# A change to a kernel

A Trainium2 kernel in raw Bass. Each change is traced through the code before it is run; then its result is given, and at the end why.

## The inputs

From the reference program:

~~~python
D_MODEL = 1024
BATCH = 1
SEQ = 512
DEPTH = 2
HEAD_DIM = 64
ROPE_THETA = 10000.0
NORM_EPS = 1e-6
BLOCK = 128
A_HEADS = 6
IDX_HEADS = 8
IDX_DIM = 64
TOPK_MAX = 256
B_GROUPS = ((128, 1), (512, 4), (2048, 16))
B_HEADS_PER_GROUP = 4
B_HEADS = B_HEADS_PER_GROUP * len(B_GROUPS)
C_HEADS = 8
C_KV_HEADS = 2
C_WINDOW = 128
N_BRANCHES = 3
D_FF = 4 * D_MODEL
IN_WIDTHS = (A_HEADS * HEAD_DIM, HEAD_DIM, HEAD_DIM,
             IDX_HEADS * IDX_DIM, IDX_DIM, IDX_HEADS,
             B_HEADS * HEAD_DIM, B_HEADS * HEAD_DIM, B_HEADS * HEAD_DIM,
             C_HEADS * HEAD_DIM, C_KV_HEADS * HEAD_DIM, C_KV_HEADS * HEAD_DIM,
             N_BRANCHES * D_MODEL)
IN_WIDTH = sum(IN_WIDTHS)
SB_HEADS = 4
MLA_HEADS = 4
RWKV_HEADS = 8
SB_WIDTH = SB_HEADS * HEAD_DIM
MLA_WIDTH = MLA_HEADS * HEAD_DIM
RWKV_WIDTH = RWKV_HEADS * HEAD_DIM
MIX_WIDTH = SB_WIDTH + MLA_WIDTH + RWKV_WIDTH
MLA_Q_LORA = 192
MLA_KV_LORA = 128
MLA_NOPE_DIM = 64
MLA_ROPE_DIM = 32
def setup_inputs(seed=0):
    out = dict(first_inputs(seed))
    for name, value in second_inputs(seed + 1).items():
        if name != "x":
            out[name + "_2"] = value
    return out
def setup_inputs(seed=0):
    import zlib
    import numpy as np
    out = dict(_drawn_inputs(seed))
    spreads = {}
    factors = {'idx_k_norm': 3.262,
     'sinks': 8.0,
     'mla_q_norm_2': 8.0,
     'mla_kv_norm_2': 8.0,
     'rwkv_w2_2': 3.809,
     'rwkv_a0_2': 6.695,
     'rwkv_gn_g_2': 8.0,
     'rwkv_gn_b_2': 8.0,
     'ffn_conv_b_2': 8.0}
    for name, (base, spread) in spreads.items():
        noise = np.random.default_rng([zlib.crc32(name.encode()), seed]).standard_normal(out[name].shape)
        drawn = base * np.exp(spread * noise) if base else spread * noise
        out[name] = __import__('jax').numpy.asarray(drawn.astype(out[name].dtype))
    for name, factor in factors.items():
        out[name] = (out[name] * factor).astype(out[name].dtype)
    return out
~~~

## The kernel

This version passes the check below. Parts that the changes do not touch are left out, as marked.

~~~python
from contextlib import ExitStack
import numpy as np
import concourse.bass as bass
from concourse import mybir
F32 = mybir.dt.float32
F32R = mybir.dt.float32r
I32 = mybir.dt.int32
ALU = mybir.AluOpType
ACT = mybir.ActivationFunctionType
AX_X = mybir.AxisListType.X
P = 128
L = 512
D = 1024
DC = D // P
TB = L // P
DEPTH = 2
HD = 64
# ... lines 18 to 20 left out
FF2 = 2816 // P
# ... lines 22 to 40 left out
P1_ATTN, P1_MLP, P1_IK, P1_SINK, P1_FINAL, P1_NSINK = 0, 8, 16, 17, 25, 40
N_P1 = 33
C1_INV, C1_SIGN, C1_ID, C1_ONE, C1_BLK, C1_CAUSAL, C1_WIN, C1_DIL = 0, 1, 2, 130, 258, 386, 514, 770
C1_DIL16 = C1_DIL + 4 * L
N_C1 = C1_DIL16 + 2 * P
# ... lines 46 to 53 left out
S2_V = N_PROJ2
# ... lines 55 to 62 left out
N_P2 = P2_CB + FF2
P2_OMU = N_P2
(C2_CAUSAL, C2_SBKEEP, C2_SBNEG, C2_TRI, C2_RW, C2_ND, C2_NO, C2_NDT, C2_I4, C2_RESET, C2_COS, C2_SIN) = (
    514, 1026, 1154, 1282, 1410, 1922, 2050, 2178, 2690, 3202, 3714, 4226)
N_C2 = 4738
# ... lines 68 to 70 left out
    def up(self, instruction, by=1):
        instruction.then_inc(self.sem, by)
        self.n += by
        return self.sem, self.base + self.n
class Banks:
    def __init__(self, start=0, count=8):
        self.fills, self.at, self.next, self.count = [start] * 8, {}, 0, count
# ... lines 78 to 81 left out
        self.at[name] = (b, self.fills[b], 0)
    def plan_body(self, names, times):
        at = []
        before = list(self.fills)
# ... lines 86 to 94 left out
def build(nc, d, debug=False, stop=None):
    ctx = ExitStack()
    with ctx:
# ... lines 98 to 102 left out
        def sb(name, shape, dt=F32):
            return ctx.enter_context(nc.sbuf_tensor(name, shape, dt))
        def place(name, at, *shape, dt=F32):
            n = int(np.prod(shape))
            assert at >= 0 and at + n <= ROOM
            return nc.alloc_sbuf_tensor_at(name, [P, *shape], dt, offset=BASE + 4 * at)
        h = place("h", 0, DC, L)
        cst = place("cst", 4096, 4800)
        prm = place("prm", 8896, 200)
        small = place("small", 9096, 64)
        ctx.enter_context(nc.sbuf_tensor("fence", [P, ROOM], F32))
        ps = ctx.enter_context(nc.psum_tensor("ps", [P, 8, L], F32))
        full = [sem(f"bank{b}_full") for b in range(8)]
        read = [sem(f"bank{b}_read") for b in range(8)]
        landed = [sem(f"raw{s}_landed") for s in range(4)]
        loaded = sem("loaded")
# ... lines 119 to 122 left out
        S = {n: sem(n) for n in (
            "rope_arg", "rope_sin", "squared", "root", "normed", "swapped", "roped", "ik_squared", "ik_normed",
            "relued", "iscored", "mask_ready", "row_min", "exped", "den_ready", "scaled", "sink_exped", "pt_kept", "o_kept",
            "gate_kept", "gated", "merged_ready", "h_ready", "hidden_kept", "slab_used",
            "mixed", "w_hi", "w_lo", "sq_used", "u_hi", "u_lo", "m_hi", "m_lo", "down_read", "relu_kept", "hid_sq", "prm_ready", "roots2", "mla_normed", "mla_squared", "kr_ready", "q_kept", "q_ready", "k_ready",
# ... lines 128 to 134 stand in the diff
            nc.gpsimd.sem_clear(range(nums[0], nums[-1] + 1))
            nc.all_engine_barrier()
        ident = cst[:, C1_ID:C1_ID + P]
        ones = cst[:, C1_ONE:C1_ONE + P]
        blk = cst[:, C1_BLK:C1_BLK + P]
        causal = cst[:, C1_CAUSAL:C1_CAUSAL + P]
        u_hi, u_lo = place("u_hi", 9160, DC, L, dt=F32R), place("u_lo", 13256, DC, L, dt=F32R)
# ... lines 142 to 153 left out
        def weight_room(tag, at, raws, width=2048, split_at=None):
# ... lines 155 to 161 left out
        W2 = weight_room("d", 39880, 2)
# ... lines 163 to 167 left out
        def come_ahead(sy):
            for j in range(2):
                sy.sem_inc(landed[j], 16)
        def bank_to_fill(pe, jobs, name, it=None):
            b, n, per = jobs.at[name]
            if per:
                pe.wait_ge(read[b], it * per + (n - 1))
            elif n > 1:
                pe.wait_ge(read[b], n - 1)
            return b
        def bank_filled(eng, jobs, name, it=None):
# ... lines 179 to 181 left out
        def read_of(jobs, name, it=None):
            b, n, per = jobs.at[name]
            return read[b], (it * per + n if per else n)
# ... lines 185 to 191 left out
        def norm_sum(pe, jobs, name, sq):
            b = bank_to_fill(pe, jobs, name)
            for c in range(DC):
                pe.wait_ge(S["squared"], c + 1)
# ... lines 196 to 210 stand in the diff
                nc.gpsimd.tensor_tensor(total, sq[:, 0, :] if c == 1 else total, sq[:, c % sq.shape[1], :], ALU.add)\
# ... lines 212 to 224 stand in the diff
                pe.wait_ge(*last_read)
            for tb in range(TB):
                m = nc.tensor.transpose(RSTD[:, tb * P:(tb + 1) * P], flat[:, tb, :], ident)
            m.then_inc(S["turned"], 1)
        normed = place("normed", 13256, DC, L)
# ... lines 230 to 243 left out
        def wait_low(pe, c):
            pe.wait_ge(S["u_lo_dve" if c % 2 else "u_lo"], c // 2 + 1)
# ... lines 246 to 253 left out
        def norm_apply(dve, gain, r, x, dst=None, lo=False):
# ... lines 255 to 270 left out
            eng.tensor_tensor(u_lo[:, c, :], x[:, c % 4, :], u_hi[:, c, :].bitcast(F32), ALU.subtract).then_inc(S["u_lo"], 1)
# ... lines 272 to 274 left out
        def split_w_hi(act, W, k, count, width=2048):
            raw, hi, lo = W
            nc.scalar.activation(hi[:, k % 2, 0:width], raw[:, k % raw.shape[1], 0:width], ACT.Copy).then_inc(S["w_hi"], 1)
        def split_w_lo(dve, W, k, count, width=2048):
# ... lines 279 to 282 left out
        def product3(out, w_hi, w_lo, x_hi, x_lo, start, stop):
            nc.tensor.matmul(out, w_hi, x_hi, start=start, stop=False)
            nc.tensor.matmul(out, w_hi, x_lo, start=False, stop=False)
            return nc.tensor.matmul(out, w_lo, x_hi, start=False, stop=stop)
        def dense_tile(pe, jobs, name, W, k, half, first_wait=None, it=None, x=None, first=0):
# ... lines 288 to 297 left out
        SLABS = (0, S1_V, S1_V + 3, 2, 3, 4, 13, 1, 5, 6, 7, 8, 9, 10, 11, 12, S1_V + 1, S1_V + 2)
        WA_raw, WA_lo = place("raw_a", 19912, 4, 2048), place("w_lo_a", 19912, 4, 2048, dt=F32R)
        WA_hi = place("w_hi_a", 28104, 3, 2048, dt=F32R)
        AHEAD = 2
        squares8 = place("squares8", 13256, DC, L)
# ... lines 303 to 308 left out
        def next_hi(act, i):
            act.wait_ge(S["ahead"], 16 * (AHEAD + 1))
            nc.scalar.activation(WA_hi[:, i, :], WA_raw[:, i, :], ACT.Copy).then_inc(S["next_hi"], 1)
        def next_lo(dve, i):
# ... lines 313 to 318 stand in the diff
            @block.sync
            def _(sy):
                sy.dma_start(swp[:, 0, :].bitcast(I32), d["pos"]).then_inc(landed[0], 16)
                sy.dma_start(cst[:, 0:C1_ID], d["cst1"][:, 0:C1_ID]).then_inc(landed[0], 16)
                for c in range(DC):
# ... lines 324 to 335 stand in the diff
                m.then_inc(full[b], 1)
                token_turn(pe)
# ... lines 338 to 385 left out
        for layer in range(DEPTH):
# ... lines 387 to 429 left out
                def _(sy, jobs=jobs):
                    come_ahead(sy)
                    for i, k in list(enumerate(SLABS))[AHEAD:]:
                        if i >= 4:
                            b, n, _ = jobs.at[last_of(i - 4)]
                            sy.wait_ge(full[b], n)
                        sy.dma_start(WA_raw[:, i % 4, :], w1_slab(layer, k)[:, 0:2048]).then_inc(landed[i % 4], 16)
# ... lines 437 to 487 left out
                    act.sem_inc(S["w_hi"], AHEAD)
# ... lines 489 to 543 left out
                def _(pool):
                    for c in range(0, DC, 2):
                        low_part(pool, nc.gpsimd, c, S["u_lo"])
                    for i in range(FULL_LO, len(SLABS)):
                        split_a_lo(nc.gpsimd, i, S["slab_lo"])
# ... lines 549 to 662 left out
                def _(sy, jobs=jobs):
                    last_b = max(k for k, unit in enumerate(units) if unit[0] == "B")
                    for e in range(2):
                        bank, n, _ = jobs.at["logits", last_b, 1, e]
                        sy.wait_ge(full[bank], n)
                    fetch_ahead(sy, WC[0], d["w1"], S1_MERGE, SLOT)
# ... lines 669 to 938 left out
                def _(pool):
                    square_adds(pool, sq_sum, four)
# ... lines 941 to 976 left out
                        dve.sem_inc(S["h_ready"], 1)
# ... lines 978 to 983 left out
            close_block()
            HF = FF1 // 2
            hid_hi, hid_lo = place("hid_hi", 17352, HF, L, dt=F32R), place("hid_lo", 25544, HF, L, dt=F32R)
# ... lines 987 to 993 stand in the diff
            before = list(jobs.fills)
            jobs.plan_body([("up", t) for t in range(HF)] + [("down", n) for n in range(DC)], 2)
            per_half = [(jobs.fills[b] - before[b]) // 2 for b in range(8)]
            jobs.plan("sum")
            with nc.Block() as block:
                @block.sync
                def _(sy, jobs=jobs):
                    def fetch(k, j):
                        sy.dma_start(WF[0][:, j, :], d["w1"][bass.ds(layer, 1), bass.ds(k, 1), :, 0:2048]
                                     .rearrange("a b p c -> p (a b c)")).then_inc(landed[j], 16)
                    come_ahead(sy)
                    with sy.Fori(1, NS) as it:
# ... lines 1006 to 1015 stand in the diff
                        pe.sem_inc(full[b], 1)
                        pe.sem_inc(read[b], 1)
                    pe.sem_inc(S["slab_used"], 1)
                    for hf in range(2):
# ... lines 1020 to 1028 left out
                                    m.then_inc(full[b], 1)
                        for t in range(2, HF):
# ... lines 1031 to 1037 stand in the diff
                                t = 2 * k + c
                                pe.wait_ge(S["hidden_kept"], hf * HF + (t + 1))
# ... lines 1040 to 1048 left out
                            if k < HF // 2 - 1:
                                m.then_inc(S["slab_used"], 1)
                    pe.wait_ge(S["w_lo"], 2 * NS)
                    pe.wait_ge(S["hidden_kept"], 2 * HF)
# ... lines 1053 to 1068 stand in the diff
                        eng.wait_ge(S["slab_used"], hf * (HF // 2 - 1) + 1)
                    elif k == -1:
                        for b in range(8):
                            eng.wait_ge(full[b], hf * per_half[b] + before[b])
# ... lines 1073 to 1078 left out
                def _(act, jobs=jobs):
                    act.sem_inc(S["w_hi"], AHEAD)
                    for hf in range(2):
                        def split(k):
                            if AHEAD * (hf == 0) <= k < NS:
                                act.wait_ge(landed[k % 2], hf * (8 * NS) + 16 * (k // 2 + 1))
                                slab_done(act, jobs, k - 2, hf)
                                split_w_hi(act, WF, k, None)
# ... lines 1087 to 1090 left out
                        for t in range(HF):
# ... lines 1092 to 1094 left out
                            act.wait_ge(S["relu_kept"], hf * HF + (t + 1))
                            nc.scalar.activation(hid_hi[:, row(t), :], hid[:, t % 2, :], ACT.Copy).then_inc(S["m_hi"], 1)
                            if t % 2 == 1:
                                split(t // 2 + 2)
# ... lines 1099 to 1107 stand in the diff
                    token_root(act, jobs, "sum")
                @block.gpsimd
                def _(pool):
                    pool.sem_inc(S["w_lo"], AHEAD)
                    for c in range(0, DC, 2):
                        low_part(pool, nc.gpsimd, c, S["u_lo"])
                    for hf in range(2):
                        for k in range(AHEAD * (hf == 0), NS):
# ... lines 1116 to 1126 stand in the diff
                            x = hid[:, t % 2, :]
                            nc.vector.tensor_tensor(x, x, x, ALU.mult).then_inc(S["relu_kept"], 1)
                            dve.wait_ge(S["m_hi"], hf * HF + (t + 1))
                            nc.vector.tensor_tensor(hid_lo[:, row(t), :], x, hid_hi[:, row(t), :].bitcast(F32), ALU.subtract)\
# ... lines 1131 to 1139 stand in the diff
                            if hf == 1:
                                dve.wait_ge(*read_of(jobs, ("down", n), hf))
# ... lines 1142 to 1168 stand in the diff
        ckv = place("ckv", IN2 + 4096, L)[:, :]
        krs = place("krs", IN2 + 4608, L)[:, :]
        rw_in = place("rw_in", IN2 + 5120, 14, L)
        rr, rk, rv = (rw_in[:, PAIRS * i:PAIRS * (i + 1), :] for i in range(3))
# ... lines 1173 to 1180 stand in the diff
        sc2 = place("sc2", 22472, 6, L)
# ... lines 1182 to 1187 left out
        before = place("before", 15304, PAIRS, L)[:, :, :]
        ZO = {0: 0, 1: 512, 3: 896, 2: 1024}
        zs = [place(f"zs{i}", 26568 + 1280 * i, 1280)[:, :] for i in range(2)]
# ... lines 1191 to 1198 stand in the diff
            WDAD, GD2 = T2_RW + 12, T2_RW + 13
# ... lines 1200 to 1213 left out
                    jobs.plan(("kk", KK_AT.index(n)))
# ... lines 1215 to 1237 stand in the diff
                            sy.dma_start(mla_w[:, :], d["w2"][bass.ds(layer, 1), S2_MLA, :, 0:2048].rearrange("a p c -> p (a c)"))\
                              .then_inc(landed[3], 16)
                    sy.wait_ge(landed[3], 16)
                @block.tensor
                def _(pe, jobs=jobs):
                    for n, t in enumerate(TILES):
# ... lines 1244 to 1246 left out
                        ns = (0, 1) if n == 0 else (n,) if n > 1 else ()
# ... lines 1248 to 1254 stand in the diff
                                m = product3(ps[:, b, :], w_hi, w_lo, u_hi[:, c, :], u_lo[:, c, :], c == 0, c == DC - 1)
# ... lines 1256 to 1293 left out
                def _(act, jobs=jobs):
                    def split(i):
                        if i <= len(SLABS):
                            act.wait_ge(landed[i % 3], 16 * (i // 3 + 1))
                            if i >= 2:
# ... lines 1299 to 1308 stand in the diff
                        if t < T2_RW:
                            dst = [sbqk[:, 0, :], sbqk[:, 1, :], sbqk[:, 2, :], sbqk[:, 3, :], cq[:, 0, :], cq[:, 1, :],
                                   ckv, krs][t]
                            nc.scalar.activation(dst, ps[:, b, :], ACT.Copy).then_inc(read[b], 1)
# ... lines 1313 to 1344 left out
                        if n in KKROOT_AT:
                            p = KKROOT_AT.index(n)
                            act.wait_ge(*read_of(jobs, ("kk", p)))
                            nc.scalar.activation(alpha[:, p, :], alpha[:, p, :], ACT.Sqrt).then_inc(S["kk_root"], 1)
                    for tb in range(TB):
                        b = bank_filled(act, jobs, ("v", tb))
# ... lines 1351 to 1360 stand in the diff
                                                ALU.subtract).then_inc(S["slab_lo"], 1)
                @block.vector
# ... lines 1363 to 1373 stand in the diff
                    sn = cst[64:96, C2_SIN:C2_SIN + L]
                    for n, t in enumerate(TILES):
# ... lines 1376 to 1593 left out
                        nc.gpsimd.tensor_copy(mk[64:96, hd, :], cq[64:96, 1, :]).then_inc(S["k_ready"], 1)
# ... lines 1595 to 1722 left out
            AFTER = {"p2": ("ip2", ALU.add), "mt": ("q2", ALU.subtract), "m2": ("im2", ALU.add)}
# ... lines 1724 to 1951 left out
            with nc.Block() as block:
                @block.sync
                def _(sy, jobs=jobs):
                    b, n, _ = jobs.at["y", NCH - 3]
                    sy.wait_ge(full[b], n)
                    fetch_ahead(sy, W2[0], d["w2"], S2_WO, 2048)
# ... lines 1958 to 2032 left out
                def _(dve, jobs=jobs):
# ... lines 2034 to 2043 left out
                    for g in range(NR + 1):
                        for s in range(len(SOLVE)):
                            if g < NR:
# ... lines 2047 to 2055 left out
                                for res, *_ in SOLVE[s]:
                                    if res in AFTER:
                                        dst, op = AFTER[res]
# ... lines 2059 to 2079 left out
            hid2_hi, hid2_lo = place("hid2_hi", 17352, FF2, L, dt=F32R), place("hid2_lo", 28616, FF2, L, dt=F32R)
            cv2, ge = place("cv2", 52168, L)[:, :], place("ge", 52680, L)[:, :]
            WO_hi, WO_lo = place("wo_hi", 17352, 4, 2048, dt=F32R), place("wo_lo", 25544, 4, 2048, dt=F32R)
            WO_raw = place("wo_raw", 25544, 4, 2048)
# ... lines 2084 to 2090 stand in the diff
            N_RING = FF2 + FF2 // 2
            ROUNDS = 5
            HEAD = FF2 - 4 * ROUNDS
# ... lines 2094 to 2113 left out
            def ln_pe(pe, name, tok, src, ready, first):
                b = bank_to_fill(pe, jobs, name)
                for c in range(DC):
                    pe.wait_ge(ready, first + c + 1)
                    m = nc.tensor.matmul(ps[:, b, tok], ones, src[:, c, tok], start=(c == 0), stop=(c == DC - 1))
                m.then_inc(full[b], 1)
# ... lines 2120 to 2127 left out
            def ln_root(act, name, tok, room):
                act.wait_ge(*read_of(jobs, name))
                nc.scalar.activation(room[0][:, tok], room[0][:, tok], ACT.Sqrt).then_inc(S["root"], 1)
            def ln_shift(act, i, tok, bias, split):
                for c in range(DC):
                    act.wait_ge(S["normed"], DC * i + c + 1)
                    if split:
                        nc.scalar.activation(u_hi[:, c, tok], h[:, c, tok], ACT.Identity, bias=prm_col(bias + c))\
                          .then_inc(S["u_hi"], 1)
                        act.wait_ge(S["u_hi"], DC * i + c + 1)
                    nc.scalar.activation(h[:, c, tok], h[:, c, tok], ACT.Identity, bias=prm_col(bias + c)).then_inc(S["ln_out"], 1)
# ... lines 2139 to 2144 left out
            def ln_variance(dve, name, tok, room):
                b = bank_filled(dve, jobs, name)
                nc.vector.tensor_scalar(room[0][:, tok], ps[:, b, tok], 1.0 / D, 1e-5, ALU.mult, ALU.add).then_inc(read[b], 1)
            def ln_apply(dve, i, tok, room, gain, own):
                dve.wait_ge(S["root"], i + 1)
                dve.wait_ge(*own.up(nc.vector.reciprocal(room[0][:, tok], room[0][:, tok])))
                for c in range(DC):
                    nc.vector.scalar_tensor_tensor(h[:, c, tok], h[:, c, tok], prm_col(gain + c), room[0][:, tok], ALU.mult, ALU.mult)\
                      .then_inc(S["normed"], 1)
# ... lines 2154 to 2159 left out
            with nc.Block() as block:
                @block.sync
                def _(sy, jobs=jobs):
# ... lines 2163 to 2170 left out
                    for j in range(2):
                        sy.wait_ge(S["w_lo"], j + 1)
                        sy.dma_start(W2[0][:, j, :], d["w2"][bass.ds(layer, 1), S2_UP + j, :, 0:2048].rearrange("a p c -> p (a c)"))\
                          .then_inc(landed[j], 16)
                    with sy.Fori(1, N_RING // 2) as it:
                        for j in range(2):
                            sy.wait_ge(S["w_lo"], it * 2 + (N_LO + j - 1))
# ... lines 2178 to 2183 stand in the diff
                        pe.sem_inc(full[b], 1)
                        pe.sem_inc(read[b], 1)
# ... lines 2186 to 2229 left out
                    with pe.Fori(0, ROUNDS) as it:
                        for j in range(4):
# ... lines 2232 to 2238 stand in the diff
                            t = 2 * k + c
                            pe.wait_ge(S["hidden_kept"], t + 2)
                            for n in range(DC):
                                b = jobs.at["down", n][0]
                                if t == 0:
                                    bank_to_fill(pe, jobs, ("down", n))
                                f = slice(n * P, (n + 1) * P)
                                m = product3(ps[:, b, :], w_hi[:, c, f], w_lo[:, c, f], hid2_hi[:, t, :], hid2_lo[:, t, :],
# ... lines 2247 to 2260 stand in the diff
                    for k in range(4):
                        act.wait_ge(landed[k], 16)
                        src = W2[0][:, k, :] if k < 2 else WO_raw[:, k, :]
                        nc.scalar.activation(WO_hi[:, k, :], src, ACT.Copy).then_inc(S["w_hi"], 1)
# ... lines 2265 to 2290 left out
                    for g in range(FF2 + 2, N_RING):
# ... lines 2292 to 2300 stand in the diff
                    added = Signal(S["added"])
                    def add(acc, src, ready, first, chunks, tok):
                        for c in chunks:
                            pool.wait_ge(ready, first + c + 1)
                            if c > 1:
                                pool.wait_ge(S["added"], added.n)
                            added.up(nc.gpsimd.tensor_tensor(acc[:, tok], src[:, 0, tok] if c == 1 else acc[:, tok], src[:, c, tok],
                                                             ALU.add))
# ... lines 2309 to 2319 left out
                    def rest(k):
                        pool.wait_ge(S["m_hi"], k + 1)
                        nc.gpsimd.tensor_tensor(at(hid2_lo, k), ge, at(hid2_hi, k).bitcast(F32), ALU.subtract)\
                          .then_inc(S["hidden_kept"], 1)
                    for k in range(HEAD):
                        rest(k)
# ... lines 2326 to 2331 stand in the diff
                    def wo_lo(k):
                        dve.wait_ge(S["w_hi"], k + 1)
                        src = W2[0][:, k, :] if k < 2 else WO_raw[:, k, :]
                        nc.vector.tensor_tensor(WO_lo[:, k, :], src, WO_hi[:, k, :].bitcast(F32), ALU.subtract).then_inc(S["w_lo"], 1)
# ... lines 2336 to 2340 left out
                        dve.sem_inc(S["h_ready"], 1)
# ... lines 2342 to 2383 left out
                            pair(("conv", j), ("up", j), it * 4 + (j + HEAD), it, j)
# ... lines 2385 to 2404 stand in the diff
    w = w[:, cols]
    k, n = w.shape
# ... lines 2407 to 2491 left out
    for i, on in enumerate((a < b, a <= b) * 2):
# ... lines 2493 to 2513 left out
    prm = np.zeros((DEPTH, P, N_P1), np.float32)
# ... lines 2515 to 2525 left out
    prm = np.zeros((DEPTH, P, N_P2), np.float32)
    for l in range(DEPTH):
        for n, at in (("rwkv_mu", P2_MU), ("rwkv_w0", P2_W0), ("rwkv_a0", P2_A0), ("rwkv_k_k", P2_KK), ("rwkv_k_a", P2_KA),
                      ("rwkv_r_k", P2_RK), ("rwkv_gn_g", P2_GNG), ("rwkv_gn_b", P2_GNB), ("mla_kv_norm", P2_KVN),
                      ("ln1_g", P2_LN1G), ("ln1_b", P2_LN1B), ("ln2_g", P2_LN2G), ("ln2_b", P2_LN2B),
                      ("ffn_conv_w", P2_CW), ("ffn_conv_b", P2_CB)):
# ... lines 2532 to 2550 left out
~~~

## The check

Each version is built for the chip and then run in the instruction-level simulator with its race detector on. The run must end, and the outputs must be finite and agree with the reference within bounds. A version can fail by a data race, a semaphore race, a deadlock, NaN or inf, wrong values, a read of memory that it has not written, or a refusal by the build. The simulator fills memory that was never written with NaN and refuses most reads of bytes that still belong to an earlier tile.

## Change 1, to the kernel above

~~~diff
--- before.py
+++ after.py
@@ -128,7 +128,7 @@
             "sb_exp", "sb_abs", "sb_soft", "sb_masked", "sb_arg", "sb_weight", "centered", "shifted", "act_act", "gelu", "lora_in",
             "wa_ready", "kk_sq", "kk_root", "decayed", "chunk_in", "expanded", "first_masked", "sq_plus", "nd_ready",
             "solved", "alpha_in", "ahead", "rv", "ln_out", "scaled_in", "state_ready",
-            "lora_landed", "slab_lo", "kept_exp", "factored", "biased", "weighed", "spread", "turned", "next_hi", "next_lo", "scanned", "added", "u_lo_dve")}
+            "lora_landed", "slab_lo", "kept_exp", "factored", "biased", "weighed", "spread", "turned", "next_hi", "next_lo", "kept_prm", "scanned", "added", "u_lo_dve")}
         def close_block():
             nums = [s.num for s in sems]
             assert nums == list(range(nums[0], nums[0] + len(nums)))
@@ -196,15 +196,15 @@
                 m = nc.tensor.matmul(ps[:, b, :], ones, sq[:, c % 4, :], start=(c == 0), stop=(c == DC - 1))
                 m.then_inc(full[b] if c == DC - 1 else S["sq_used"], 1)
         RSTD = ps[:, 7, :]
-        by_token = small[:, 44:44 + TB]
-        flat = place("flat", 19400, TB, P)
+        token_cols = small[:, 44:44 + TB]
+        flat = place("flat", 10696, TB, P)
         def token_sum(pe, b, c, sq):
             for tb in range(TB):
                 m = nc.tensor.matmul(ps[:, b, 2 * tb:2 * tb + 2], sq[:, tb * P:(tb + 1) * P], ones[:, 0:2],
                                      start=(c == 0 and tb == 0), stop=(c == DC - 1), skip_group_check=True)
             return m
-        def square_adds(pool, total, sq):
-            for c in range(1, DC - 1):
+        def square_adds(pool, total, sq, count=DC - 1):
+            for c in range(1, count):
                 pool.wait_ge(S["squared"], c + 1)
                 if c > 1:
                     pool.wait_ge(S["sq_used"], c - 1)
@@ -212,13 +212,13 @@
                   .then_inc(S["sq_used"], 1)
         def token_root(act, jobs, name):
             act.wait_ge(*read_of(jobs, name))
-            nc.scalar.activation(by_token, by_token, ACT.Sqrt).then_inc(S["root"], 1)
-        def token_inverse(dve, jobs, name, own):
+            nc.scalar.activation(token_cols, token_cols, ACT.Sqrt).then_inc(S["root"], 1)
+        def token_inverse(dve, jobs, name, own, roots=1, eps=1e-6):
             b = bank_filled(dve, jobs, name)
-            nc.vector.tensor_scalar(by_token, ps[:, b, 0:2 * TB:2], 1.0 / D, 1e-6, ALU.mult, ALU.add).then_inc(read[b], 1)
-            dve.wait_ge(S["root"], 1)
-            dve.wait_ge(*own.up(nc.vector.reciprocal(by_token, by_token)))
-            nc.vector.tensor_copy(flat[:, :, :], by_token.unsqueeze(2).to_broadcast([P, TB, P])).then_inc(S["spread"], 1)
+            nc.vector.tensor_scalar(token_cols, ps[:, b, 0:2 * TB:2], 1.0 / D, eps, ALU.mult, ALU.add).then_inc(read[b], 1)
+            dve.wait_ge(S["root"], roots)
+            dve.wait_ge(*own.up(nc.vector.reciprocal(token_cols, token_cols)))
+            nc.vector.tensor_copy(flat[:, :, :], token_cols.unsqueeze(2).to_broadcast([P, TB, P])).then_inc(S["spread"], 1)
         def token_turn(pe, last_read=None):
             pe.wait_ge(S["spread"], 1)
             if last_read is not None:
@@ -313,6 +313,26 @@
             dve.wait_ge(S["next_hi"], i + 1)
             nc.vector.tensor_tensor(WA_lo[:, i, :], WA_raw[:, i, :], WA_hi[:, i, :].bitcast(F32), ALU.subtract)\
               .then_inc(S["next_lo"], 1)
+        SLABS2 = (10, 2, 3, 6, 7, 4, 5, 8, 9, 0, 1)
+        WP_raw, WP_lo = place("raw_p", 17352, 3, 2048), place("w_lo_p", 17352, 3, 2048, dt=F32R)
+        WP_hi = place("w_hi_p", 23496, 2, 2048, dt=F32R)
+        NORM_GAIN, NORM_SHIFT = 48, 56
+        def fetch_next2(sy, layer, room):
+            sy.wait_ge(S["kept_prm"], 1)
+            sy.dma_start(prm[:, 0:N_P2], d["prm2"][layer:layer + 1].rearrange("a p c -> p (a c)")).then_inc(S["ahead"], 16)
+            sy.wait_ge(*room)
+            for i in range(AHEAD):
+                sy.dma_start(WP_raw[:, i, :], d["w2"][layer:layer + 1, SLABS2[i], :, 0:2048].rearrange("a p c -> p (a c)"))\
+                  .then_inc(S["ahead"], 16)
+        def next_hi2(act, i):
+            act.wait_ge(S["ahead"], 16 * (AHEAD + 1))
+            nc.scalar.activation(WP_hi[:, i, :], WP_raw[:, i, :], ACT.Copy).then_inc(S["next_hi"], 1)
+        def next_lo2(dve, i):
+            dve.wait_ge(S["next_hi"], i + 1)
+            nc.vector.tensor_tensor(WP_lo[:, i, :], WP_raw[:, i, :], WP_hi[:, i, :].bitcast(F32), ALU.subtract)\
+              .then_inc(S["next_lo"], 1)
+        def last_in(jobs, bank):
+            return max((n, name) for name, (b, n, _) in jobs.at.items() if b == bank)[1]
         jobs = Banks()
         jobs.plan("sum")
         with nc.Block() as block:
@@ -324,12 +344,12 @@
                     sy.dma_start(h[:, c, :], d["x"][c]).then_inc(loaded, 16)
                 sy.dma_start(cst[:, C1_ID:C1_CAUSAL], d["cst1"][:, C1_ID:C1_CAUSAL]).then_inc(landed[1], 16)
                 fetch_next(sy, 0)
-                sy.dma_start(cst[:, C1_CAUSAL:N_C1], d["cst1"][:, C1_CAUSAL:N_C1]).then_inc(landed[1], 16)
-                sy.wait_ge(landed[1], 32)
+                sy.dma_start(cst[:, C1_CAUSAL:N_C1], d["cst1"][:, C1_CAUSAL:N_C1]).then_inc(landed[2], 16)
+                sy.wait_ge(landed[2], 16)
             @block.tensor
             def _(pe, jobs=jobs):
                 b = bank_to_fill(pe, jobs, "sum")
-                pe.wait_ge(landed[1], 32)
+                pe.wait_ge(landed[1], 16)
                 for c in range(DC):
                     pe.wait_ge(S["squared"], c + 1)
                     m = token_sum(pe, b, c, squares8[:, c, :])
@@ -987,7 +1007,7 @@
             hid = place("hid", 33736, 2, L)
             NS = HF
             sq_sum = hid[:, 0, :]
-            LATE = 4
+            LATE = 4 if layer < DEPTH - 1 else 12
             def row(t):
                 return (t + LATE) % HF
             jobs = Banks(start=1)
@@ -1006,10 +1026,15 @@
                         for j in range(2):
                             sy.wait_ge(S["w_lo"], it * 2 + (j - 1))
                             fetch(it * 2 + (S1_UP + j), j)
+                    room = S["slab_used"], 1 + (HF // 2 - 1) + 5
                     if layer < DEPTH - 1:
                         sy.wait_ge(S["normed"], DC)
-                        sy.wait_ge(S["slab_used"], 1 + (HF // 2 - 1) + 5)
+                        sy.wait_ge(*room)
                         fetch_next(sy, layer + 1)
+                    else:
+                        for c in (slice(0, C1_ID), slice(C2_CAUSAL, N_C2)):
+                            sy.dma_start(cst[:, c], d["cst2"][:, c]).then_inc(loaded, 16)
+                        fetch_next2(sy, 0, room)
                 @block.tensor
                 def _(pe, jobs=jobs):
                     for b in range(8):
@@ -1031,7 +1056,7 @@
                             if t % 2 == 0:
                                 pe.wait_ge(S["w_lo"], hf * NS + (t // 2 + 1))
                             dense_tile(pe, jobs, ("up", t), WF, t // 2, t % 2, it=hf)
-                        for k in range(HF // 2 - LATE // 2 * hf):
+                        for k in range(HF // 2 - hf):
                             pe.wait_ge(S["w_lo"], hf * NS + (HF // 2 + k + 1))
                             w_hi, w_lo = (w[:, k % 2, :].rearrange("p (k c) -> p k c", c=D) for w in WF[1:])
                             for c in range(2):
@@ -1053,16 +1078,18 @@
                     for n in range(DC):
                         b = jobs.at["down", n][0]
                         f = slice(n * P, (n + 1) * P)
-                        for t in range(HF - LATE, HF):
+                        for t in range(HF - 2, HF):
                             w_hi, w_lo = (w[:, t // 2 % 2, :].rearrange("p (k c) -> p k c", c=D) for w in WF[1:])
                             m = product3(ps[:, b, :], w_hi[:, t % 2, f], w_lo[:, t % 2, f], hid_hi[:, row(t), :], hid_lo[:, row(t), :],
                                          False, t == HF - 1)
                         m.then_inc(full[b], 1)
                     b = bank_to_fill(pe, jobs, "sum")
-                    pe.wait_ge(S["sq_used"], DC - 2)
+                    pe.wait_ge(S["sq_used"], DC - 3)
                     token_sum(pe, b, 0, sq_sum)
-                    pe.wait_ge(S["squared"], DC)
-                    token_sum(pe, b, DC - 1, squares8[:, DC - 1, :]).then_inc(full[b], 1)
+                    for c in (DC - 2, DC - 1):
+                        pe.wait_ge(S["squared"], c + 1)
+                        m = token_sum(pe, b, c, squares8[:, c, :])
+                    m.then_inc(full[b], 1)
                     token_turn(pe, read_of(jobs, ("down", 7), 1))
                 def slab_done(eng, jobs, k, hf):
                     if k == -2:
@@ -1099,9 +1126,8 @@
                         for k in range(HF // 2 + 2, NS):
                             split(k)
                     nc.scalar.activation(small[:, 40:41], ones[:, 0:1], ACT.Sqrt)
-                    if layer < DEPTH - 1:
-                        for i in range(AHEAD):
-                            next_hi(act, i)
+                    for i in range(AHEAD):
+                        (next_hi if layer < DEPTH - 1 else next_hi2)(act, i)
                     for c in range(DC):
                         act.wait_ge(S["h_ready"], c + 1)
                         nc.scalar.activation(squares8[:, c, :], h[:, c, :], ACT.Square).then_inc(S["squared"], 1)
@@ -1116,11 +1142,24 @@
                             pool.wait_ge(S["w_hi"], hf * NS + (k + 1))
                             nc.gpsimd.tensor_tensor(WF[2][:, k % 2, :], WF[0][:, k % 2, :], WF[1][:, k % 2, :].bitcast(F32),
                                                     ALU.subtract).then_inc(S["w_lo"], 1)
-                    square_adds(pool, sq_sum, squares8)
+                    if layer == DEPTH - 1:
+                        nc.gpsimd.memset(small[:, NORM_SHIFT:NORM_SHIFT + DC], 0.0)
+                        pool.wait_ge(loaded, 32)
+                        for c in (C2_RW, C2_RW + P, C2_ND, C2_NO, C2_NDT):
+                            nc.gpsimd.tensor_copy(cst[HD:P, c:c + HD], cst[HD:P, c + HD:c + P])
+                        i4 = cst[:, C2_I4:C2_I4 + 512].rearrange("p (k b c) -> p k b c", b=2, c=HD)
+                        nc.gpsimd.tensor_copy(i4[0:HD, :, 1, :], i4[0:HD, :, 0, :])
+                        nc.gpsimd.tensor_copy(i4[HD:P, :, 0, :], i4[HD:P, :, 1, :]).then_inc(S["k_ready"], 1)
+                    square_adds(pool, sq_sum, squares8, DC - 2)
+                    if layer == DEPTH - 1:
+                        pool.wait_ge(S["k_ready"], 1)
                 @block.vector
                 def _(dve, jobs=jobs):
                     dve.sem_inc(S["hid_sq"], 2)
                     apply_and_low(dve, P1_MLP)
+                    if layer == DEPTH - 1:
+                        nc.vector.tensor_copy(small[:, NORM_GAIN:NORM_GAIN + DC], prm[:, P1_FINAL:P1_FINAL + DC])\
+                          .then_inc(S["kept_prm"], 1)
                     for hf in range(2):
                         for t in range(HF):
                             dve.wait_ge(*read_of(jobs, ("up", t), hf))
@@ -1131,9 +1170,9 @@
                               .then_inc(S["hidden_kept"], 1)
                             dve.wait_ge(S["hidden_kept"], hf * HF + (t + 1))
                             dve.sem_inc(S["hid_sq"], 1)
-                        if hf == 1 and layer < DEPTH - 1:
+                        if hf == 1:
                             for i in range(AHEAD):
-                                next_lo(dve, i)
+                                (next_lo if layer < DEPTH - 1 else next_lo2)(dve, i)
                         for n in range(DC):
                             b = bank_filled(dve, jobs, ("down", n), hf)
                             nc.vector.tensor_tensor(h[:, n, :], h[:, n, :], ps[:, b, :], ALU.add).then_inc(read[b], 1)
@@ -1142,27 +1181,6 @@
                                 dve.sem_inc(S["h_ready"], 1)
                     token_inverse(dve, jobs, "sum", Signal(dve_own))
             close_block()
-        with nc.Block() as block:
-            @block.sync
-            def _(sy):
-                for c in (slice(0, C1_ID), slice(C2_CAUSAL, N_C2)):
-                    sy.dma_start(cst[:, c], d["cst2"][:, c]).then_inc(loaded, 16)
-                sy.wait_ge(loaded, 32)
-            @block.gpsimd
-            def _(pool):
-                pool.wait_ge(loaded, 32)
-                for c in (C2_RW, C2_RW + P, C2_ND, C2_NO, C2_NDT):
-                    nc.gpsimd.tensor_copy(cst[HD:P, c:c + HD], cst[HD:P, c + HD:c + P])
-                i4 = cst[:, C2_I4:C2_I4 + 512].rearrange("p (k b c) -> p k b c", b=2, c=HD)
-                nc.gpsimd.tensor_copy(i4[0:HD, :, 1, :], i4[0:HD, :, 0, :])
-                nc.gpsimd.tensor_copy(i4[HD:P, :, 0, :], i4[HD:P, :, 1, :]).then_inc(S["k_ready"], 1)
-                pool.wait_ge(S["k_ready"], 1)
-            @block.vector
-            def _(dve):
-                for c in range(DC):
-                    nc.vector.scalar_tensor_tensor(h[:, c, :], h[:, c, :], prm[:, P1_FINAL + c:P1_FINAL + c + 1], RSTD,
-                                                   ALU.mult, ALU.mult).then_inc(S["normed"], 1)
-        close_block()
         IN2 = ROOM - 12288
         sbqk, sbv = place("sbqk", IN2, 4, L), place("sbv", IN2 + 2048, TB, SB_HEADS * HD)
         cq = place("cq", IN2 + 3072, 2, L)
@@ -1173,8 +1191,6 @@
         wdad, gd = rw_in[:, 12, :], rw_in[:, 13, :]
         mla_w = place("mla_w", IN2 - 2048, 2048)
         o2_hi, o2_lo = u_hi, u_lo
-        WP_raw, WP_lo = place("raw_p", 17352, 3, 2048), place("w_lo_p", 17352, 3, 2048, dt=F32R)
-        WP_hi = place("w_hi_p", 23496, 2, 2048, dt=F32R)
         asig, wsig = place("asig", 29640, PAIRS, L), place("wsig", 31688, PAIRS, L)
         mq, mk = place("mq", 17352, MLA_HEADS, L), place("mk", 19400, MLA_HEADS, L)
         mv = place("mv", 21448, TB, MLA_HEADS * HD)
@@ -1191,8 +1207,14 @@
         sp = [place(f"sp{i}", 29128 + 1280 * i, 1280)[:, :] for i in range(2)]
         def prm_col(c):
             return prm[:, c:c + 1]
+        def apply_kept(c):
+            nc.vector.scalar_tensor_tensor(h[:, c, :], h[:, c, :], small[:, NORM_GAIN + c:NORM_GAIN + c + 1], RSTD,
+                                           ALU.mult, ALU.mult).then_inc(S["normed"], 1)
+        def shifted_low(eng, ops, c, done):
+            eng.wait_ge(S["ln_out"], c + 1)
+            ops.tensor_tensor(u_lo[:, c, :], h[:, c, :], u_hi[:, c, :].bitcast(F32), ALU.subtract).then_inc(done, 1)
         for layer in range(DEPTH):
-            SLABS = (10, 2, 3, 6, 7, 4, 5, 8, 9, 0, 1)
+            SLABS = SLABS2
             TILES = [2 * k + half for k in SLABS for half in range(2)]
             AT = {t: n for n, t in enumerate(TILES)}
             MIXED = {t: i for i, t in enumerate(t for t in TILES if t >= T2_RW)}
@@ -1215,23 +1237,20 @@
             for tb in range(TB):
                 jobs.plan(("v", tb))
             def slab_ready(pe, i):
-                if i < 2:
-                    pe.wait_ge(S["w_lo"], i + 1)
-                else:
+                if i >= AHEAD:
                     pe.wait_ge(S["slab_lo"], i - 1)
             with nc.Block() as block:
                 @block.sync
                 def _(sy, jobs=jobs):
-                    sy.dma_start(prm[:, 0:N_P2], d["prm2"][bass.ds(layer, 1)].rearrange("a p c -> p (a c)"))\
-                      .then_inc(loaded, 16)
-                    for i, k in enumerate((*SLABS, S2_V)):
+                    come_ahead(sy)
+                    for i, k in list(enumerate((*SLABS, S2_V)))[AHEAD:]:
                         if i >= 3:
                             b, n, _ = jobs.at["t", TILES[2 * (i - 3) + 1]]
                             sy.wait_ge(full[b], n)
                         sy.dma_start(WP_raw[:, i % 3, :],
                                      d["w2"][bass.ds(layer, 1), k, :, 0:2048].rearrange("a p c -> p (a c)"))\
                           .then_inc(landed[i % 3], 16)
-                        if i == 1:
+                        if i == 2:
                             sy.dma_start(lora, d["w2"][bass.ds(layer, 1), S2_LORA, :, 0:1024].rearrange("a p c -> p (a c)"))\
                               .then_inc(S["lora_landed"], 16)
                         if i == 3:
@@ -1248,7 +1267,7 @@
                         bs = [bank_to_fill(pe, jobs, ("t", TILES[x])) for x in ns]
                         for c in range(DC):
                             if n == 0:
-                                pe.wait_ge(S["u_lo"], c + 1)
+                                wait_low(pe, c)
                             for b, x in zip(bs, ns):
                                 w_hi, w_lo = (w.rearrange("p (k c) -> p k c", c=256)[:, c, x % 2 * P:(x % 2 + 1) * P]
                                               for w in (WP_hi[:, i % 2, :], WP_lo[:, i % 3, :]))
@@ -1299,10 +1318,13 @@
                                 b, n, _ = jobs.at["t", TILES[2 * (i - 2) + 1]]
                                 act.wait_ge(full[b], n)
                             nc.scalar.activation(WP_hi[:, i % 2, :], WP_raw[:, i % 3, :], ACT.Copy).then_inc(S["w_hi"], 1)
+                    act.sem_inc(S["w_hi"], AHEAD)
                     for c in range(DC):
-                        nc.scalar.activation(u_hi[:, c, :], h[:, c, :], ACT.Copy).then_inc(S["u_hi"], 1)
-                        if c in (0, 3):
-                            split(int(c == 3))
+                        act.wait_ge(S["normed"], c + 1)
+                        for dst, done in ((u_hi, "u_hi"), (h, "ln_out")):
+                            nc.scalar.activation(dst[:, c, :], h[:, c, :], ACT.Identity,
+                                                 bias=small[:, NORM_SHIFT + c:NORM_SHIFT + c + 1]).then_inc(S[done], 1)
+                            act.wait_ge(S["u_hi"], c + 1)
                     act.wait_ge(S["prm_ready"], 1)
                     for n, t in enumerate(TILES):
                         b = bank_filled(act, jobs, ("t", t))
@@ -1351,10 +1373,8 @@
                         nc.scalar.activation(sbv[:, tb, :], ps[:, b, 0:256], ACT.Copy).then_inc(read[b], 1)
                 @block.gpsimd
                 def _(pool):
-                    for c in range(DC):
-                        pool.wait_ge(S["u_hi"], c + 1)
-                        nc.gpsimd.tensor_tensor(u_lo[:, c, :], h[:, c, :], u_hi[:, c, :].bitcast(F32), ALU.subtract)\
-                          .then_inc(S["u_lo"], 1)
+                    for c in range(0, DC, 2):
+                        shifted_low(pool, nc.gpsimd, c, S["u_lo"])
                     for i in range(2, len(SLABS) + 1):
                         pool.wait_ge(S["w_hi"], i + 1)
                         nc.gpsimd.tensor_tensor(WP_lo[:, i % 3, :], WP_raw[:, i % 3, :], WP_hi[:, i % 2, :].bitcast(F32),
@@ -1363,11 +1383,11 @@
                 def _(dve, jobs=jobs):
                     own = Signal(dve_own)
                     chain = lambda i: dve.wait_ge(*own.up(i))
-                    for i in range(2):
-                        dve.wait_ge(S["w_hi"], i + 1)
-                        nc.vector.tensor_tensor(WP_lo[:, i, :], WP_raw[:, i, :], WP_hi[:, i, :].bitcast(F32), ALU.subtract)\
-                          .then_inc(S["w_lo"], 1)
-                    dve.wait_ge(loaded, 16)
+                    for c in range(DC):
+                        apply_kept(c)
+                        if c % 2 == 0 and c > 0:
+                            shifted_low(dve, nc.vector, c - 1, S["u_lo_dve"])
+                    shifted_low(dve, nc.vector, DC - 1, S["u_lo_dve"])
                     nc.vector.tensor_scalar(prm[:, P2_OMU:P2_OMU + 14], prm[:, P2_MU:P2_MU + 14], -1.0, 1.0,
                                             ALU.mult, ALU.add).then_inc(S["prm_ready"], 1)
                     cs = cst[64:96, C2_COS:C2_COS + L]
@@ -2084,7 +2104,8 @@
             NT = L // 2
             TOK = [slice(0, NT), slice(NT, L)]
             ln1_room = [place(n, at, *shape) for n, at, shape in (("nrm1", 33736, (L,)), ("nx1", 34248, (L,)), ("lsq1", 34760, (DC, L)))]
-            ln2_room = [place(n, at, *shape) for n, at, shape in (("nrm2", 17352, (L,)), ("nx2", 17864, (L,)), ("lsq2", 18376, (DC, L)))]
+            hsum2, ln2_room = place("hsum2", 9160, L)[:, :], [None, place("nx2", 9672, L), squares8]
+            EARLY = 6
             hsum, qsum = place("hsum", 38856, L)[:, :], place("qsum", 39368, L)[:, :]
             N_LO = 4
             LO_POOL = 5
@@ -2178,6 +2199,8 @@
                             fetch(it * 2 + (S2_UP + j), j)
                     sy.wait_ge(S["w_lo"], N_LO + N_RING - 2)
                     fetch(S2_UP + N_RING - 1, 0)
+                    if layer < DEPTH - 1:
+                        fetch_next2(sy, layer + 1, (S["slab_used"], 4))
                 @block.tensor
                 def _(pe, jobs=jobs):
                     for b in range(8):
@@ -2232,7 +2255,7 @@
                             pe.wait_ge(S["w_lo"], it * 4 + (N_LO + HEAD + j + 1))
                             dense_tile(pe, jobs, ("conv", j), W2, j, 0, it=it)
                             dense_tile(pe, jobs, ("up", j), W2, j, 1, it=it)
-                    for k in range(FF2 // 2):
+                    for k in range(FF2 // 2 - 1):
                         pe.wait_ge(S["w_lo"], N_LO + FF2 + k + 1)
                         w_hi, w_lo = (w[:, k % 2, :].rearrange("p (k c) -> p k c", c=D) for w in W2[1:])
                         for c in range(2):
@@ -2247,14 +2270,30 @@
                                              t == 0, t == FF2 - 1)
                                 if t == FF2 - 1:
                                     m.then_inc(full[b], 1)
-                        if k < FF2 // 2 - 1:
-                            m.then_inc(S["slab_used"], 1)
+                        m.then_inc(S["slab_used"], 1)
+                    pe.wait_ge(S["w_lo"], N_LO + N_RING)
+                    pe.wait_ge(S["hidden_kept"], FF2 + 1)
+                    w_hi, w_lo = (w[:, (FF2 // 2 - 1) % 2, :].rearrange("p (k c) -> p k c", c=D) for w in W2[1:])
+                    for n in range(DC):
+                        b = jobs.at["down", n][0]
+                        f = slice(n * P, (n + 1) * P)
+                        for c in range(2):
+                            t = FF2 - 2 + c
+                            m = product3(ps[:, b, :], w_hi[:, c, f], w_lo[:, c, f], hid2_hi[:, t, :], hid2_lo[:, t, :], False, c == 1)
+                        m.then_inc(full[b], 1)
                     b = bank_to_fill(pe, jobs, "mean2")
+                    pe.wait_ge(S["added"], 3 * (DC - 1) + EARLY - 1)
+                    nc.tensor.matmul(ps[:, b, :], ones, hsum2, start=True, stop=False)
+                    for c in range(EARLY, DC):
+                        pe.wait_ge(*read_of(jobs, ("down", c)))
+                        m = nc.tensor.matmul(ps[:, b, :], ones, h[:, c, :], start=False, stop=(c == DC - 1))
+                    m.then_inc(full[b], 1)
+                    b = bank_to_fill(pe, jobs, "var2")
                     for c in range(DC):
-                        pe.wait_ge(*read_of(jobs, ("down", c)))
-                        m = nc.tensor.matmul(ps[:, b, :], ones, h[:, c, :], start=(c == 0), stop=(c == DC - 1))
+                        pe.wait_ge(S["squared"], 2 * DC + c + 1)
+                        m = token_sum(pe, b, c, squares8[:, c, :])
                     m.then_inc(full[b], 1)
-                    ln_pe(pe, "var2", slice(0, L), ln2_room[2], S["squared"], 2 * DC)
+                    token_turn(pe, read_of(jobs, last_in(jobs, 7)))
                 @block.scalar
                 def _(act, jobs=jobs):
                     act.sem_inc(S["gelu"], 1)
@@ -2292,9 +2331,13 @@
                         act.wait_ge(landed[g % 2], 16 * (g // 2 + 2))
                         act.wait_ge(S["slab_used"], g - FF2 - 1)
                         split_w_hi(act, W2, g, None)
+                    nc.scalar.activation(small[:, 40:41], ones[:, 0:1], ACT.Sqrt)
+                    if layer < DEPTH - 1:
+                        act.wait_ge(S["slab_used"], FF2 // 2 - 1)
+                        for i in range(AHEAD):
+                            next_hi2(act, i)
                     ln_squares(act, 2, slice(0, L), ln2_room)
-                    ln_root(act, "var2", slice(0, L), ln2_room)
-                    ln_shift(act, 2, slice(0, L), P2_LN2B, False)
+                    token_root(act, jobs, "var2")
                 @block.gpsimd
                 def _(pool, jobs=jobs):
                     pool.sem_inc(S["hidden_kept"], 1)
@@ -2326,6 +2369,7 @@
                     with pool.Fori(0, ROUNDS) as it:
                         for j in range(4):
                             rest(it * 4 + (j + HEAD))
+                    add(hsum2, h, S["h_ready"], 2 * DC, range(1, EARLY), slice(0, L))
                 @block.vector
                 def _(dve, jobs=jobs):
                     own = Signal(dve_own)
@@ -2385,20 +2429,34 @@
                     own.n += FF2
                     for g in range(FF2 + 2, N_RING):
                         split_w_lo(dve, W2, g, N_LO + g + 1)
+                    nc.vector.tensor_copy(small[:, NORM_GAIN:NORM_GAIN + 2 * DC], prm[:, P2_LN2G:P2_LN2G + 2 * DC])\
+                      .then_inc(S["kept_prm"], 1)
                     for n in range(DC):
                         b = bank_filled(dve, jobs, ("down", n))
                         nc.vector.scalar_tensor_tensor(h[:, n, :], h[:, n, :], ALPHA, ps[:, b, :], ALU.mult, ALU.add)\
                           .then_inc(read[b], 1)
-                    for n in range(DC):
                         dve.wait_ge(*read_of(jobs, ("down", n)))
+                        dve.sem_inc(S["h_ready"], 1)
+                        if n in (1, 3) and layer < DEPTH - 1:
+                            next_lo2(dve, n // 2)
                     ln_center(dve, "mean2", slice(0, L), ln2_room)
-                    ln_variance(dve, "var2", slice(0, L), ln2_room)
-                    ln_apply(dve, 2, slice(0, L), ln2_room, P2_LN2G, own)
+                    token_inverse(dve, jobs, "var2", own, 3, 1e-5)
             close_block()
         with nc.Block() as block:
+            @block.vector
+            def _(dve):
+                for c in range(DC):
+                    apply_kept(c)
+            @block.scalar
+            def _(act):
+                for c in range(DC):
+                    act.wait_ge(S["normed"], c + 1)
+                    nc.scalar.activation(h[:, c, :], h[:, c, :], ACT.Identity, bias=small[:, NORM_SHIFT + c:NORM_SHIFT + c + 1])\
+                      .then_inc(S["ln_out"], 1)
             @block.sync
             def _(sy):
                 for c in range(DC):
+                    sy.wait_ge(S["ln_out"], c + 1)
                     sy.dma_start(d["out"][c], h[:, c, :]).then_inc(stored, 16)
                 sy.wait_ge(stored, 16 * DC)
 def _slabs(w, cols):
~~~

### Trace

1. Hunks in order.
- A new semaphore `kept_prm`.
- `by_token` becomes `token_cols`, and `flat` moves from 19400 to 10696.
- `square_adds` and `token_inverse` gain parameters.
- `SLABS2`, `WP_*`, `fetch_next2`, `next_hi2`, `next_lo2` and `last_in` are added.
- Start block: the last cst1 piece moves to `landed[2]`.
- MLP block: `LATE` is 12 in the last layer, with cst2, prm2 and slab prefetch, a down loop one longer, the last pair held back, and sums over 6+2 chunks.
- The standalone final-norm block is removed.
- Second stack: the first block takes slabs 0 and 1 ready-made and applies gain and shift from `small` 48..63.
- FFN block: prefetch, early mean sum, per-token variance.
- Last block: norm, shift, store.

2. Start block. `landed[1]` now gets one increment of 16, for columns C1_ID to C1_CAUSAL, and PE waits for 16. PE reads `ones` and `ident`, both inside that piece. `landed[2]` has one DMA and its own wait for 16. No count is shared by two DMAs.

3. `flat` at 10696. `u_hi` starts at 9160, so 10696 is exactly row 3, ending at 11208. In the MLP block it is written after DVE has consumed every "down" bank of half 1. PE completes matmuls in program order, so the "up" reads of `u_hi` are over. In the attention merge block the use of `u_hi` is in left-out lines.

4. `small` has 64 columns. `token_cols` is 44..47, gain is 48..55, shift is 56..63. The Sqrt scratch is column 40. Nothing overlaps. Gain is written by DVE and shift by the pool `memset` before the block closes, and both are read in the next block. For later layers one copy of 16 columns from `P2_LN2G` fills both, which requires `P2_LN2B = P2_LN2G + 8`; the definitions are left out.

5. cst2 over cst in the last MLP block. The DMAs touch columns 0:2 and 514:4738; the block's PE and ACT use `ident` 2..129 and `ones` 130..257. Pool waits `loaded` 32, the full count of two DMAs, before its copies. prm2 waits `kept_prm`, which DVE raises after `apply_and_low` has read the MLP gains and after the final gain is copied. Closed by `sy.wait_ge(S["kept_prm"], 1)`.

6. Geometry of the MLP rooms. `hid_hi` is at 17352 and `hid_lo` at 25544; the difference is 8192 = 16*512, so HF = 16, and `hid_lo` ends at 33736 where `hid` starts. `WP_raw[0]` is 17352..19400, which is `hid_hi` rows 0..3. `WP_raw[1]` is 19400..21448, which is rows 4..7. `WP_hi[0:2]` is 23496..27592, which is `hid_hi` rows 12..15 and `hid_lo` rows 0..3.

7. Which t sits in those rows? With `LATE` = 12, `row(t) = (t + 12) % 16`. t=0..3 give rows 12..15, t=4 gives row 0, t=9 gives row 5, t=10 gives row 6, t=11 gives row 7, t=15 gives row 11. So `WP_raw[0]` covers t=4..7, `WP_raw[1]` covers t=8..11, and `WP_hi` covers t=0..3 in hi and t=4..7 in lo.

8. What does the room wait guarantee? `room = S["slab_used"], 1 + (HF // 2 - 1) + 5` = 13. Increments: 1 at the start; half 0 gives 7 (k=0..6, by `if k < HF // 2 - 1`); half 1 now runs k=0..6, one each. The value 13 is reached after half 1's k=0..4, that is t=0..9. The matmuls of k=5 read `hid_hi` for t=10 and 11, rows 6 and 7, at 20424..21448. `fetch_next2` issues `WP_raw[1]` with no wait beyond `room`.

9. Does another wait on the sync queue cover k=5? The last fetch of the `Fori(1, NS)` loop waits `w_lo` 30 at it=15, j=1. That is the split of local slab 13, which reuses the slot of slab 11, down k=3. This is weaker than 13. `kept_prm` comes early in the block. The cst2 DMAs use `loaded`, which sync does not wait on. Nothing there reaches k=5.

10. Could the PE be ahead for another reason? PE's own k=5 wait is on `w_lo` 16+8+5+1 = 30 and `hidden_kept`, neither tied to the prefetch. When `slab_used` turns 13, k=5 still has 2*8*3 = 48 matmuls to issue, reading rows 6 and 7 for all eight banks. ACT may even write these rows around then, since only `hidden_kept` up to t=9 is implied. The lines of the product inside the k loop are left out, but ACT writes `hid_hi[:, row(t), :]` and the printed tail reads `row(t)`, so the data for t=10 and 11 can only be there.

11. Cross-check with the old prefetch. `WA_raw[0:2]` is 19912..24008, rows 5..12; with `LATE` = 4 these are t=1..8, done within k=0..4. So 13 is right for `fetch_next`. For the new room the last needed t is 11, in k=5, which would be 14. The second-stack call uses rows 0..7 = t=0..7 with `slab_used` 4, k=0..3, and is exact. The finding concerns only the last MLP layer.

12. Remaining MLP counts. `square_adds(..., DC - 2)` gives 5 increments and PE waits `DC - 3` = 5; chunks 6 and 7 are then added. The tail t=14,15 uses slot 7 % 2 = 1. `ahead` reaches 16*3 = 48, matching the wait in `next_hi2`. ACT's `WP_hi` write covers only t=0..7, finished by 13.

13. FFN block. `added` is 21 + 5 = 26 and PE waits 3*7 + 6 - 1 = 26. `hidden_kept` is 1 + 22, and PE waits FF2 + 1 = 23. `next_hi2` waits `slab_used` 10, so t=0..19 are finished; `WP_hi` spans `hid2_hi` rows 12..19. `hsum2`, `nx2` and `flat` occupy separate rows of `u_hi`.

14. Final block. `apply_kept` raises `normed`, ACT waits it per chunk, sync waits `ln_out` per chunk. Each store is ordered.

15. Weighing. The unordered pair is the DMA write of `WP_raw[1]` against PE reads of `hid_hi` rows 6 and 7 in the last MLP layer, half 1, k=5. It exists on every schedule, and the earlier blocks show nothing that fails sooner. The Trainium skill's DMA page, "DMA: Bandwidth & Descriptors", says ordering comes from semaphore waits, and the wait is one slab short. The forecast is a data race, with corrupted values as its consequence.

Verdict before the run: it fails with a data race (chance of passing: 5 in 100).

### Result

The version failed with a data race.

~~~text
RaceCondition: Single-core race (core 0)
WRITE(raw_p_87) without proper synchronization with prior op READ(hid_hi_11911) which is PE instruction #7779, but this WRITE is only synchronized with PE instructions through #7758. The current op is SDMA packets on HWDGE queue of SP (qSPDynamicHW) engines 0,1,2,3,4,5,6,7,8,9,10,11,12,13,14,15 (#158 on engine 0).
Prior Instruction I-13509 :  PE Matmult out=[dt.float32@ps_set+3072:[[4096, 128], [1, 512]]] in=[dt.float32r@hid_hi_11911_set+3072:[[8192, 128], [1, 512]], dt.float32r@w_lo_f_77_set+2816:[[4096, 128], [1, 128]]] start_tensor_calc=False stop_tensor_calc=False tile_size=(128, 128) tile_position=(0, 0) 
Current Instruction I-11956 :  SP DMACopy out=[dt.float32@raw_p_87_set+2048:[[6144, 128], [1, 2048]]] in=[dt.float32@in_w2_set+557056:[[2176, 128], [1, 2048]]] queue=qSPDynamicHW mode=Copy oob_is_err=True cce_op=AluOpType.bypass single_packet=False ant_dge_precooked=True  update:S[ahead]+=16
~~~

## Trying a fix

Steps 8 and 10 found this fault: the write is `WP_raw[1]` (`raw_p_87` +2048); the read is `hid_hi` +3072, row 6, t=10, k=5, n=6. PE #7779 is 21 matmuls past #7758, seven products of three, so 13 ends exactly at k=4.

~~~diff
--- before.py
+++ after.py
@@ -1027,5 +1027,5 @@
                             sy.wait_ge(S["w_lo"], it * 2 + (j - 1))
                             fetch(it * 2 + (S1_UP + j), j)
-                    room = S["slab_used"], 1 + (HF // 2 - 1) + 5
+                    room = S["slab_used"], 1 + (HF // 2 - 1) + (5 if layer < DEPTH - 1 else 6)
                     if layer < DEPTH - 1:
                         sy.wait_ge(S["normed"], DC)
~~~

In the last layer the wait becomes 14, reached after k=5, so rows 0 to 7 are free before either slab lands. Half 1 raises 15 in all, and neither k=5 nor k=6 depends on the prefetch, so no deadlock follows. The earlier layers keep 13 and the second stack's 4 covers its rows. The remaining risk is a second fault in the rewritten norms, whose helpers are partly left out. Chance of passing: 77 in 100.

The patched version failed with a data race.

~~~text
RaceCondition: Serialization hazard (Pool instruction with Q7 core 4 reading SBUF partitions 64-79 then Pool instruction with Q7 core 0 reading SBUF partitions 64-79): the earlier instruction is Pool instruction #273 and engine Pool is only synchronized with Pool instructions through #271 when the current instruction issues; two Q7 cores both reading, or both writing, the same 16 SBUF partitions at the same time can corrupt data and hang the Pool engine (seen on trn2 hardware). Make the Pool engine wait for the earlier instruction's completion before it issues the current one.
Earlier instruction:
I-14030 :  PL TensorTensor wait:S[w_hi]>=32 out=[dt.float32r@w_lo_f_77_set+2048:[[4096, 128], [1, 2048]]] in=[dt.float32@raw_f_75_set+2048:[[4096, 128], [1, 2048]], dt.float32@w_hi_f_76_set+2048:[[4096, 128], [1, 2048]]] op=AluOpType.subtract  update:S[w_lo]++1
Current instruction:
[cut]
~~~

### A second try, on top of the first

The first fault is gone; another that it hid now shows. Pool #273 is the split that raises `w_lo` to 32, whose core 4 reads partitions 64-79. The current instruction is cut; likely it is the first `cst[HD:P]` copy, which starts at partition 64, so core 0 reads them. The change moved the copies here from a block of their own, behind a barrier, and waits only for `loaded`. `w_lo` counts 2 + 14 + 16 = 2 * NS, so a wait for that covers #273. Two neighbours have the same slip: the `memset` of all partitions has no wait before the copies, and `square_adds` runs before the `k_ready` wait. The wait moves ahead of both, with the `memset` after the copies, where its cores match `square_adds`.

~~~diff
--- before.py
+++ after.py
@@ -1144,5 +1144,5 @@
                                                     ALU.subtract).then_inc(S["w_lo"], 1)
                     if layer == DEPTH - 1:
-                        nc.gpsimd.memset(small[:, NORM_SHIFT:NORM_SHIFT + DC], 0.0)
+                        pool.wait_ge(S["w_lo"], 2 * NS)
                         pool.wait_ge(loaded, 32)
                         for c in (C2_RW, C2_RW + P, C2_ND, C2_NO, C2_NDT):
@@ -1151,7 +1151,7 @@
                         nc.gpsimd.tensor_copy(i4[0:HD, :, 1, :], i4[0:HD, :, 0, :])
                         nc.gpsimd.tensor_copy(i4[HD:P, :, 0, :], i4[HD:P, :, 1, :]).then_inc(S["k_ready"], 1)
+                        pool.wait_ge(S["k_ready"], 1)
+                        nc.gpsimd.memset(small[:, NORM_SHIFT:NORM_SHIFT + DC], 0.0)
                     square_adds(pool, sq_sum, squares8, DC - 2)
-                    if layer == DEPTH - 1:
-                        pool.wait_ge(S["k_ready"], 1)
                 @block.vector
                 def _(dve, jobs=jobs):
~~~

Both switches between whole-tile and half-tile Pool work now have a completion wait: `w_lo` 32 before the copies, `k_ready` 1 after them. Neither count depends on the sums, so no deadlock is added. PE's wait for the last `sq_used` comes after the `memset`, so the next block reads written shifts. What remains is a further hidden fault in the second stack, whose helpers are partly left out. Chance of passing: 77 in 100.

The patched version passed the check.

The run confirms the two repairs together: the split and the half-partition copies are now ordered on Pool. The second message is cut before its current instruction, so the `cst[HD:P]` copy is inferred from its start partition. The patched version was not run on a chip, and moving the `memset` was not tested alone.

The patch cures both faults. It orders more than is needed in one place: `WP_raw[0]` needs only 12 and waits for 14.

"Half 1 raises 15 in all" is false: it raises 7, and the total is 15.

## Why change 1 failed

A DMA may overwrite a room that compute engines have used only when a wait, an explicit drain or a barrier orders it after every such use of its bytes. The Trainium skill's page "DMA: Bandwidth & Descriptors" says that DMA engines do not wait on semaphores and that any such wait happens on the issuing sequencer before dispatch. Before the change, these slabs were fetched in the first block of the second stack, behind the barriers of `close_block`.

The second rule concerns Pool. A Q7 core counts from the operand's start partition, so an operand that starts at `HD` gives partitions to another core than a whole tile does. The skill's page "GPSIMD Engine Reference" says that consecutive Pool instructions are no barrier between cores. Before the change, the close of the MLP block stood before the copies, and the removed block's `k_ready` wait and closing barrier stood after them.

A chip is open to harm from the first fault: nothing held the write back from the k=5 reads. That was not run on hardware. The Pool hazard is real on trn2 too.

The trace in hindsight. The forecast was right, by the right cause. Steps 7 and 8 decided it, and step 11 gave the needed 14 and why 13 suited the other layers. The first message settles the reads of step 10, whose product lines inside the k loop are left out.

Step 10's remark that ACT may still write these rows is false. In half 1, k=4 waits for `w_lo` 29, which needs ACT's split of local slab 12, and ACT makes that split after its last `hid_hi` write of the half. The last sentence of step 2 holds only for `landed[1]` and `landed[2]`, since `landed[0]`, `loaded` and `ahead` each take several DMAs.

The trace missed the second fault. Step 5 checks the Pool copies against the `loaded` count only, and not against the Pool instructions before and after them. The first race hid this until it was mended.

Step 4 rests on unseen `P2_LN2B`, step 3 on unseen merge lines, and step 13 takes 21 earlier `added` increments from left-out lines.

To carry over. When a prefetch is moved to a new overlapping room and the row rotation of the old tenant changes, map each overlapped row back to its tile index and recount the semaphore value after that tile's last reader, separately for each layer variant.
